# A change to a kernel

A Trainium2 kernel in raw Bass. Each change is traced through the code before it is run; then its result is given, and at the end why.

## The inputs

From the reference program:

~~~python
D_MODEL = 1024
BATCH = 1
SEQ = 256
DEPTH = 2
N_MIXERS = 2
HEAD_DIM = 64
N_HEADS = D_MODEL // HEAD_DIM
ATTN_WIDTH = N_HEADS * HEAD_DIM
ROPE_THETA = 10000.0
NORM_EPS = 1e-6
NSA_KV_HEADS = 2
NSA_GROUP = N_HEADS // NSA_KV_HEADS
NSA_KV_WIDTH = NSA_KV_HEADS * HEAD_DIM
NSA_BRANCHES = 3
CMP_LEN = 32
CMP_STRIDE = 16
CMP_HIDDEN = 256
SLC_LEN = 64
SLC_TOP = 16
WIN_LEN = 512
NSA_IN = ATTN_WIDTH + 6 * NSA_KV_WIDTH + ATTN_WIDTH + NSA_BRANCHES * N_HEADS
SLC_Q_BLOCK = 32
WIN_Q_BLOCK = 128
DIL_PATTERNS = ((128, 1), (512, 4), (2048, 16))
DIL_GROUP_HEADS = (N_HEADS - 2 * (N_HEADS // 3), N_HEADS // 3, N_HEADS // 3)
DIL_IN = 4 * ATTN_WIDTH
DIL_Q_BLOCK = 32
CHUNK = 64
Q_BLOCK = 128
NEG_INF = -1e30
LN_EPS = 1e-5
RMS_EPS = 1e-6
MLA_HEADS = 8
MLA_Q_RANK = 384
MLA_KV_RANK = 256
MLA_NOPE = 64
MLA_ROPE = 32
MLA_V = 64
SWA_HEADS = 8
SWA_KV_HEADS = 2
SWA_WINDOW = 128
SWA_LEFT_CHUNKS = SWA_WINDOW // CHUNK
FOX_HEADS = 8
CK_HEADS = 8
CK_LEFT_CHUNKS = 8
def setup_inputs(seed=0):
    out = dict(first_inputs(seed))
    for name, value in second_inputs(seed + 1).items():
        if name != "x":
            out[name + "_2"] = value
    return out
def setup_inputs(seed=0):
    import zlib
    import numpy as np
    out = dict(_drawn_inputs(seed))
    spreads = {}
    factors = {'norm_g': 4.83,
     'ada_b': 4.11,
     'nsa_pe_k': 8.0,
     'nsa_pe_v': 8.0,
     'nsa_ck_w1': 3.87,
     'nsa_ck_w2': 3.81,
     'ab_q_norm_2': 8.0,
     'ab_kv_norm_2': 8.0,
     'ab_sinks_2': 8.0,
     'cd_rel_bias_2': 7.991}
    for name, (base, spread) in spreads.items():
        noise = np.random.default_rng([zlib.crc32(name.encode()), seed]).standard_normal(out[name].shape)
        drawn = base * np.exp(spread * noise) if base else spread * noise
        out[name] = jnp.asarray(drawn.astype(out[name].dtype))
    for name, factor in factors.items():
        out[name] = (out[name] * factor).astype(out[name].dtype)
    return out
~~~

## The kernel

This version passes the check below. Parts that the changes do not touch are left out, as marked.

~~~python
from contextlib import ExitStack
import numpy as np
import concourse.bass as bass
from concourse import mybir
P = 128
D = 1024
T = 256
NT = T // P
KT = D // P
H = 16
DH = 64
HALF = DH // 2
SLOTS = 2
SLOT = 3072
ADA_W = 512
ADA_K = KT // 2
EARLY = (2, 0, 3, 1)
LATE_BLOCKS = ((0, 4), (0, 5), (1, 2), (1, 3), (1, 0), (1, 1), (1, 4), (1, 5))
LATE_NSA = 6
NSA_C, NSA_W = 8, 358
# ... lines 21 to 23 left out
OUT_C, OUT_W, OUT_K = 4, 512, KT // 2
LATE = len(LATE_BLOCKS)
# ... lines 26 to 58 left out
    def done(self, ins, sem=None):
# ... lines 60 to 69 left out
class Signals:
    def __init__(self, ctx, nc, stage, names):
        self.s = {n: ctx.enter_context(nc.semaphore(f"{stage}_{n}")) for n in names.split()}
# ... lines 73 to 79 left out
def two_stacks(nc, a, out):
    with ExitStack() as ctx:
        def sem(name):
            return ctx.enter_context(nc.semaphore(name))
        def stage(name, names):
            return Signals(ctx, nc, name, names)
        at_byte = [-(-nc.sbuf_base // 32) * 32]
        place = {}
        def sb(name, shape, dt=F32, over=None, skip=0):
            size = -(-4 * int(np.prod(shape[1:])) // 32) * 32
            if over is None:
                place[name] = at_byte[0]
                at_byte[0] += size
                assert at_byte[0] <= nc.sbuf_top, (name, at_byte[0], nc.sbuf_top)
            else:
                place[name] = place[over] + skip
            return nc.alloc_sbuf_tensor_at(name, list(shape), dt, offset=place[name])
# ... lines 97 to 99 left out
        hTh = sb("hTh", [P, KT, T], F32R)
        u = sb("u", [P, NT, 4 * D])
        qT = sb("qT", [P, 8, T])
        kT = sb("kT", [P, 8, T])
        q2T = sb("q2T", [P, 8, T])
        ring = sb("ring", [P, SLOTS, SLOT])
        whi = [sb("whi0", [P, SLOT], F32R), sb("whi1", [P, SLOT], F32R, over="qT")]
        wlo = [sb("wlo0", [P, SLOT], F32R), sb("wlo1", [P, SLOT], F32R, over="qT", skip=4 * SLOT)]
        scr = sb("scr", [P, 4, SW + 2])
        probT = sb("probT", [P, 4, SW])
        hTl = sb("hTl", [P, KT, T], F32R, over="scr")
        hidr = sb("hidr", [P, 2, 256], over="probT", skip=2048)
        sil = sb("sil", [P, 2, T], over="u")
        act = sb("act", [P, 2, T], over="u", skip=4 * 2 * T)
        acth = sb("acth", [P, 2, T], F32R, over="u", skip=8 * 2 * T)
        actl = sb("actl", [P, 2, T], F32R, over="u", skip=12 * 2 * T)
        hT2 = sb("hT2", [P, KT, 2, T], F32R, over="u", skip=16 * 2 * T)
        gsum = sb("gsum", [P, 2, T], over="u", skip=16 * 2 * T + 8 * KT * T)
        oTl = sb("oTl", [P, OUT_K, T], F32R, over="q2T", skip=4 * OUT_K * T)
        out_lo1 = sb("out_lo1", [P, OUT_K * OUT_W], F32R, over="rotk")
        out_hi3 = sb("out_hi3", [P, OUT_K * OUT_W], F32R, over="u")
        out_lo3 = sb("out_lo3", [P, OUT_K * OUT_W], F32R, over="u", skip=24576)
        tab = sb("tab", [P, TAB_W])
        mod0 = sb("mod0", [P, 3 * D])
        cTh = sb("cTh", [P, 5, T], F32R, over="mod0")
        cTl = sb("cTl", [P, 5, T], F32R, over="mod0", skip=4 * 5 * T)
# ... lines 126 to 140 left out
        ones = sb("ones", [P, P])
# ... lines 142 to 153 left out
        G = [ctx.enter_context(nc.psum_tensor(f"G{i}", [P, 512], F32)) for i in range(4)]
        S = [ctx.enter_context(nc.psum_tensor(f"S{i}", [P, 512], F32)) for i in range(2)]
        TB = [ctx.enter_context(nc.psum_tensor(f"T{i}", [P, 512], F32)) for i in range(2)]
        SB = [S, G[0:2]]
# ... lines 158 to 174 left out
        q_gain, kv_gain = small[:, 0:384], small[:, 384:640]
        sinks, forget = small[:, 640:648], small[:, 648:656]
        csil = small[:, 656:656 + KT]
# ... lines 178 to 183 stand in the diff
        sc_flat = kT[:, 4:6, :].rearrange("p a t -> p (a t)")[:, 0:NT * H * NCMP]
        sc = sc_flat.rearrange("p (h n) -> p h n", n=NCMP)
        pcT = kT[0:8 * NCMP, 6:8, :].rearrange("p a t -> p (a t)").rearrange("p (b c) -> p b c", b=4)
        flat = tmp[:].rearrange("p a b -> p (a b)")
        score_cols = kT[:, 6:8, :].rearrange("p a t -> p (a t)")
        landed = [sem(f"slot{i}_landed") for i in range(SLOTS)]
# ... lines 190 to 197 left out
        bias8_free = sem("bias8_free")
        dve_step, act_step, pool_step = sem("dve_step"), sem("act_step"), sem("pool_step")
# ... lines 200 to 206 stand in the diff
        out_ready, shared_ready, item_done = sem("out_ready"), sem("shared_ready"), sem("item_done")
        proj = {n: stage(n, "full taken") for n in ("nsa_in", "dil_in", "ab_in", "uq", "ukv", "cd_in")}
        outp = stage("outp", "full taken")
        ffn = [stage(f"ffn{i}", "gu_hi gu_lo dn_hi dn_lo gu_full gate_sum up_sum silu_done hidden high act_ready tiles alpha_set") for i in range(2)]
        att = stage("att", "scores maxes probs turns turned pv outs")
        nsa_s = stage("nsa", "pos_turned pos_taken cmp_copied cmp_sub cmp_summed kc_ready blocks hidden hidden_act hid_turned hid_taken hid8 kv_full kcT_ready vbd scored cmp_exp cmp_prob cmp_turned cmp_taken cmp_out cmp_added added rot_ready keys_ready gates_exp v_ready")
        dil_s = stage("dil", "rot_ready lse_in lse_out v_ready share gated")
        ab_s = stage("ab", "c_ready nope rot_ready v_ready squared sink_in sink_exp")
        cd_s = stage("cd", "f_in f_exp f_ln f_ready cum aug_ready v_ready")
# ... lines 216 to 224 left out
        for name, count in (("nsa_in", NSA_C), ("w1", 2), ("late", LATE_NSA + 2), ("nsa_out", OUT_C),
                            ("dil_in", 2 * DIL_C), ("late_gate", 2 * (LATE - LATE_NSA)), ("dil_out", OUT_C), ("ab_in", AB_C), ("uq", 1), ("ukv", 1),
# ... lines 227 to 229 left out
            if name not in ("w1", "late", "late_gate"):
# ... lines 231 to 235 left out
        late_item = [first["late"] + i for i in range(LATE_NSA + 2)] + [first["late_gate"] + i for i in range(2 * (LATE - LATE_NSA))]
        def shared_late(c):
            return 2 <= c < LATE_NSA
        def late_part(c, half):
            return 2 * c + half + 1 if c < 2 else c + 3 if c < LATE_NSA else LATE_NSA + 2 * (c - LATE_NSA) + half + 3
        near_raw = [sb("near0", [P, ADA_K, ADA_W], over="wlo0"), sb("near1", [P, ADA_K, ADA_W], over="hTh")]
        near = sb("near", [P, ADA_K, ADA_W], over="whi0")
        w1_early = [u[:, :, 1792:2816].rearrange("p t (k w) -> p t k w", k=4), tok[:].rearrange("p t (k w) -> p t k w", k=4)]
        w1_early_landed = [sem("w1_0_landed"), sem("w1_1_landed")]
        early_raw = [sb(f"early{i}", [P, ADA_K, ADA_W], over=o, skip=s)
                     for i, (o, s) in enumerate([("u", 8192 * q) for q in range(4)] * 2)]
        def out_high(item):
            half = OUT_K * OUT_W // 2
# ... lines 249 to 252 left out
        def out_low(item):
            half = OUT_K * OUT_W // 2
            part = (wlo[0], out_lo1, wlo[1], out_lo3)[item]
            return [part[:, 0:half], part[:, half:2 * half]]
        def out_tile(parts, k):
            return parts[k // 2][:, (k % 2) * OUT_W:(k % 2 + 1) * OUT_W]
        OUT_BANK = ((0, 1), (3, 2))
# ... lines 260 to 269 left out
        def wait_landed(eng, n, more=0):
            eng.wait_ge(landed[n % SLOTS], more * 16 + 16 * (n // SLOTS + 1))
# ... lines 272 to 279 left out
        NSA_OUT_LOW = LATE_NSA - 2 + OUT_QUARTERS - 1
        def split_done(name, item):
            return NSA_OUT_LOW + 2 * APART.index(name) + item + 1 + (1 if name == "cd_out" else 0)
# ... lines 283 to 288 left out
        def released(n):
            if n in late_item:
                return late["part"], late_item.index(n) + 1
# ... lines 292 to 302 left out
                return lo_done, part0[name] + m + 3
            if name in HALVED:
                return lo_done, part0[name] + 2 * m + 2
# ... lines 306 to 312 stand in the diff
            for half in range(half0, 2):
                n = late_item[late_part(c, half) - 1]
                wait_landed(pe, n)
                w = tiles_of(n, ADA_K, ADA_W)
# ... lines 317 to 333 stand in the diff
        SHARED = ("nsa_rot", "dil_rot", "ab_rot", "cd_rot")
        drawn0, drawn_n = {}, 0
        def plan_turn(name, groups, split=False):
            turns[name] = (groups, *turn_n, split)
            turn_n[0] += len(groups)
            turn_n[1] += sum(len(takes) for g, (_, takes) in enumerate(groups) if name not in SHARED or g % 2 == 0)
# ... lines 340 to 350 left out
        def turned_all(name):
            groups, _, t0, l0, split = turns[name]
            return (turn["low"], l0 + len(groups)) if split else (turn["taken"], t0 + sum(len(takes) for _, takes in groups))
# ... lines 354 to 356 left out
        def of_tile(groups, t):
            return [(g, group) for g, group in enumerate(groups) if t is None or g // TILE_GROUPS == t]
# ... lines 359 to 364 left out
        def turn_src(name, g, take):
            rows, cols, dst, n = take
            return turn_bank(name, g)[rows[0]:rows[1], cols[0]:cols[1]].rearrange("p (n c) -> p n c", n=n)[:, :, P - dst.shape[2]:]
        def turn_pe(pe, name, ready=None, tile=None, only=None):
            groups, _, t0, l0, split = turns[name]
            for g, (srcs, takes) in of_tile(groups, tile) if only is None else ((only, groups[only]),):
# ... lines 371 to 375 left out
                elif name not in SHARED and g >= 2 and turn_bank(name, g) is turn_bank(name, g - 2):
                    pe.wait_ge(*((turn["low"], l0 + g - 1) if split else (turn["taken"], t0 + (g - 1) * len(takes))))
                for n, (src, width) in enumerate(srcs):
                    ins = pe.transpose(turn_bank(name, g)[0:width, n * P:(n + 1) * P], src, ident)
                ins.then_inc(turn["turned"], 1)
        def turn_act(act_, name, tile=None, only=None):
            groups, g0 = turns[name][0:2]
            for g, (srcs, takes) in of_tile(groups, tile) if only is None else ((only, groups[only]),):
                if name in SHARED and g % 2 == 1:
                    continue
                act_.wait_ge(turn["turned"], g0 + g + 1)
                for take in takes:
                    act_.copy(take[2], turn_src(name, g, take)).then_inc(turn["taken"], 1)
# ... lines 389 to 394 left out
        def weave_turn(pe, name, k):
            if k >= 2:
                pe.wait_ge(woven["taken"], woven0[name] + k - 1)
            for b, (src, width) in enumerate(woven_groups[name][k][0]):
                ins = pe.transpose(G[3 - k % 2][0:width, b * P:(b + 1) * P], src, ident)
            ins.then_inc(woven["turned"], 1)
        def weave_draw(dve, name, k):
            dve.wait_ge(woven["turned"], woven0[name] + k + 1)
            rows, cols, dst, n = woven_groups[name][k][1][0]
            dve.tensor_copy(dst, G[3 - k % 2][rows[0]:rows[1], cols[0]:cols[1]].rearrange("p (n c) -> p n c", n=n)).then_inc(woven["taken"], 1)
        def turn_low(dve, name, tile=None, only=None):
            groups, _, t0, _, _ = turns[name]
            for g, (srcs, takes) in of_tile(groups, tile) if only is None else ((only, groups[only]),):
                dve.wait_ge(turn["taken"], t0 + g + 1)
                rows, cols, dst, n = takes[0]
# ... lines 410 to 443 left out
        def att_pe(pe, name, behind=None, after=None, bank_free=None):
# ... lines 445 to 460 left out
            for p in range(pairs + 2):
                if p < pairs:
# ... lines 463 to 467 left out
                    for q, k, bank in two:
                        pe.matmul(bank[:, P:SW], q[:, P:T], k[:, 0:T], start=True, stop=True).then_inc(att["scores"], 1)
# ... lines 470 to 487 left out
        def att_dve(dve, tl, name, bias_of, scale_of, take, sink=None, between=None, behind=None):
# ... lines 489 to 491 left out
            for p in range(n // 2 + 2):
                for i in (2 * p, 2 * p + 1):
                    if i < n:
# ... lines 495 to 497 left out
                        s, bank, bias, h = scr[:, i % 4, :], SB[p % 2][i % 2], bias_of(i), i % H
# ... lines 499 to 509 left out
                if sink is not None and 2 * p < n and sink(2 * p) is not None:
                    rows = slice(2 * p, 2 * p + 2)
                    dve.wait_ge(att["maxes"], 2 * (b0 + 2 * p + 2))
                    done(TT(den[:, rows, :], negmax[:, rows, :], over(sinks[:, 2 * p - 8:2 * p - 6], 2, NT), ALU.add), ab_s["sink_in"])
                if p >= 2:
                    dve.wait_ge(att["pv"], b0 + 2 * p - 2)
                    o, jobs_of = att_outs(name, p - 2), slice(2 * p - 4, 2 * p - 2)
                    rows = slice((2 * p - 4) % H, (2 * p - 4) % H + 2)
                    summed = o[:, :, :, DH:DH + 1]
                    if sink is not None and sink(2 * p - 4) is not None:
                        dve.wait_ge(ab_s["sink_exp"], p - 5)
                        summed = den[:, rows, :].unsqueeze(3)
# ... lines 522 to 525 left out
        def att_act(act_, name, sink=lambda i: False, between=None, behind=None):
            n, b0 = len(att_jobs[name]), att_base[name]
            def copies(p):
                for j in (2 * p - 2, 2 * p - 1):
                    act_.wait_ge(att["turns"], b0 + j + 1)
                    if j >= 4:
                        act_.wait_ge(att["pv"], b0 + j - 3)
                    act_.copy(probT[:, j % 4, :], TB[j % 2][:, 0:SW]).then_inc(att["turned"], 1)
            for p in range(n // 2 + 1):
                if p == n // 2 - 1:
                    copies(p)
                for i in (2 * p, 2 * p + 1):
                    if i < n:
                        act_.wait_ge(att["maxes"], 2 * (b0 + i) + 2)
                        h, s = i % H, scr[:, i % 4, :]
                        act_.activation(s[:, 1:1 + P], s[:, 1:1 + P], ACT.Exp, bias=negmax[:, h, 0:1], scale=-1.0).then_inc(att["probs"], 1)
# ... lines 542 to 545 left out
                if p >= 1:
                    if p != n // 2 - 1:
                        copies(p)
                    if sink(2 * p - 2):
                        rows = slice(2 * p - 2, 2 * p)
                        act_.wait_ge(ab_s["sink_in"], p - 4)
                        act_.activation(den[:, rows, :], den[:, rows, :], ACT.Exp).then_inc(ab_s["sink_exp"], 1)
# ... lines 553 to 610 left out
        def _(sp):
            def fetch(n, src, cols):
                if n >= SLOTS:
                    sp.wait_ge(*released(n - SLOTS))
                sp.dma_start(slot_of(n, cols), src).then_inc(landed[n % SLOTS], 16)
            def group(name, srcs, cols):
# ... lines 617 to 619 left out
                if count > 2 * SLOTS:
                    with sp.Fori(1, count // SLOTS) as i:
                        for j in range(SLOTS):
# ... lines 623 to 625 left out
                            sp.dma_start(slot_of(n0 + j, cols), srcs[i * SLOTS + j]).then_inc(landed[(n0 + j) % SLOTS], 16)
# ... lines 627 to 630 left out
            for b, block_of in enumerate(EARLY):
                if b >= 2:
                    sp.wait_ge(early["part"], b - 1)
# ... lines 634 to 641 left out
            for half in range(2):
                at = slice(half * NSA_HALF, (half + 1) * NSA_HALF)
                sp.dma_start(third_raw[:, at], a["nsa_w_in"][2][:, at]).then_inc(landed[0], 16)
            def fetch_w1(i):
                sp.dma_start(w1_early[i], a["cmp_w1"][i].rearrange("p (t k w) -> p t k w", t=2, k=4)).then_inc(w1_early_landed[i], 16)
            for n in range(2, NSA_C):
                if n > 2:
                    fetch(n, a["nsa_w_in"][n], KT * NSA_W)
                if n == 2:
                    sp.wait_ge(early["full"], len(EARLY))
# ... lines 652 to 700 left out
        def _(pool):
            pool.memset(cb[:], 0.0).then_inc(consts_set, 1)
            pool.memset(mhalf[:], -0.5).then_inc(consts_set, 1)
            pool.memset(ones[:], 1.0).then_inc(consts_set, 1)
# ... lines 705 to 769 left out
            def high_quarter(quarter):
                n, w = first["nsa_out"], OUT_K * OUT_W // 4
                if quarter == 0:
                    pool.wait_ge(landed[n % 2], 16 * (n // 2 + 1))
# ... lines 774 to 785 left out
            def split_item(name):
                pool.wait_ge(used, split0[name] - 1)
                for item in range(2):
                    n = first[name] + item
                    pool.wait_ge(landed[n % 2], 16 * (n // 2 + 1))
# ... lines 791 to 854 left out
        def _(pe):
# ... lines 856 to 859 left out
            def gemm_chunk(name, st, m, j, w, n_k=KT, between=None):
                pe.wait_ge(lo_done, m * (2 if name in HALVED else 1) + (part0[name] + 1))
                wh, wl = (part[j % 2][:, 0:n_k * w].rearrange("p (k w) -> p k w", k=n_k) for part in (whi, wlo))
                for t in range(NT):
# ... lines 864 to 870 left out
                    ins.then_inc(st["full"] if t == 0 else used, 1)
# ... lines 872 to 875 left out
            def gemm(name, st, count, w, before, turn_name, ready, banks_free=None, between=None, behind=None):
# ... lines 877 to 894 left out
                chunk_part(0, 0, range(KT)).then_inc(st["full"], 1)
# ... lines 896 to 901 left out
                chunk_part(1, 0, range(turn_after, KT)).then_inc(st["full"], 1)
# ... lines 903 to 918 left out
            def wide(name, st, k0, k_n, w, free):
# ... lines 920 to 922 left out
                for t in range(NT):
                    for half in range(2):
# ... lines 925 to 929 left out
                        ins.then_inc(st["full"] if (t, half) != (1, 1) else used, 1)
# ... lines 931 to 989 left out
            def project_out(i, name, half_ready, all_ready, next_turn, next_ready, early=True):
                l0 = turns[f"o{i}"][3]
                def item(n, t, low_):
                    half, late_half = n // 2, n % 2
                    bank = G[OUT_BANK[half][t]]
# ... lines 995 to 1018 left out
                item(1, 0, 3).then_inc(outp["full"], 1)
                item(2, 0, 3)
                item(3, 0, 3).then_inc(outp["full"], 1)
                item(1, 1, 4).then_inc(outp["full"], 1)
# ... lines 1023 to 1025 left out
                item(3, 1, 4).then_inc(outp["full"], 1)
# ... lines 1027 to 1041 left out
            for b in range(len(EARLY)):
                bank = S[b % 2]
# ... lines 1044 to 1048 left out
                ins.then_inc(early["part"], 1)
# ... lines 1050 to 1055 left out
                pe.wait_ge(early["summed"], b + 1)
                at = EARLY[b] * ADA_W
                pe.matmul(early_bank[b][:], ones[:], mod0[:, at:at + ADA_W], start=True, stop=True).then_inc(early["full"], 1)
# ... lines 1059 to 1067 left out
                if b % 2 == 1:
                    for t in range(NT):
                        pe.wait_ge(early["taken"], 2 * (b // 2) + t + 1)
# ... lines 1071 to 1075 left out
            for m in range(NSA_C):
                if m >= 2:
                    pe.wait_ge(st["taken"], 2 * (m - 1))
                if m < 2:
                    first_products(m, 0, 1).then_inc(st["full"], 1)
# ... lines 1081 to 1131 left out
            def compressed_scores():
                pe.wait_ge(nsa_s["kcT_ready"], 4)
                pe.wait_ge(nsa_s["vbd"], 2)
                for pr in range(H // 2):
                    g, j = pr // 4, pr % 4
                    ins = pe.matmul(G[3][32 * j:32 * j + 32, g * T:(g + 1) * T], kc2[:, g, :], q2T[:, pr, :], start=True, stop=True)
                ins.then_inc(nsa_s["scored"], 1)
            def compressed_scores_turn():
                pe.wait_ge(nsa_s["cmp_copied"], 1)
                for t in range(NT):
                    for g in range(2):
                        at = (2 * t + g) * P
                        ins = pe.transpose(G[3][:, at:at + P], score_cols[:, g * T + t * P:g * T + (t + 1) * P], ident)
# ... lines 1145 to 1156 left out
            def nsa_behind(p):
                if p == 0:
                    wait_turned(pe, "nsa_rot")
                    compressed_kv()
# ... lines 1161 to 1170 stand in the diff
                    if p == 2:
                        pe.wait_ge(nsa_s["cmp_sub"], 1)
# ... lines 1173 to 1191 stand in the diff
                wh, wl = (part[j][:, 0:DIL_K * DIL_W].rearrange("p (k w) -> p k w", k=DIL_K) for part in (whi, wlo))
                for k in range(DIL_K):
                    if t == 0 and k % 2 == 0:
                        pe.wait_ge(lo_done, m * 2 + (part0["dil_in"] + 1 + k // 2))
                    kk, ts = j * DIL_K + k, slice(t * P, (t + 1) * P)
                    ins = split_products(G[2 * block + t][:], hTh[:, kk, ts], hTl[:, kk, ts], wh[:, k, :], wl[:, k, :],
# ... lines 1198 to 1204 left out
            dil_item(1, 1, 0, 0).then_inc(st["full"], 1)
# ... lines 1206 to 1210 left out
            def dil_block(b, block):
                pe.wait_ge(st["taken"], b * 2 - 2)
                for j in range(2):
                    for t in range(NT):
# ... lines 1215 to 1217 left out
                        elif j == 1:
                            ins.then_inc(st["full"], 1)
# ... lines 1220 to 1227 left out
                turn_pe(pe, "dil_rot", rotated, only=g)
            pe.wait_ge(proj["dil_in"]["taken"], 2 * DIL_C)
# ... lines 1230 to 1240 stand in the diff
                if p == 2:
# ... lines 1242 to 1255 stand in the diff
            project_out(1, "dil_out", (out_ready, 3), (out_ready, 4), "x0", norm_tiles(2), early=False)
            def latents_turn():
# ... lines 1258 to 1299 left out
            def decay_behind(m):
                if m == CD_C - 1:
# ... lines 1302 to 1304 left out
                    pe.matmul(S[0][:, 8:16], ones[:], f[:, 0:8], start=False, stop=True).then_inc(cd_s["cum"], 1)
# ... lines 1306 to 1322 left out
        def _(sc_e):
# ... lines 1324 to 1329 left out
            def high(name, q, j, cols, halves=(0, 1)):
                n0, k0 = first[name], split0[name]
                n = n0 + j
                sc_e.wait_ge(landed[n % 2], q * 16 + 16 * (n // 2 + 1))
                early = name in ("dil_in", "ab_in") and isinstance(q, int) and (q, j) == (0, 0)
                if not early and (not isinstance(q, int) or k0 + 2 * q + j >= 2):
                    sc_e.wait_ge(used, q * 2 + (k0 + j - 1))
                raw = third_raw if name == "nsa_in" and (q, j) == (1, 0) else ring[:, n % 2, 0:cols]
                if name in HALVED:
                    for half in halves:
                        if early:
                            sc_e.wait_ge(used, k0 - (1 if (name, half) == ("ab_in", 1) else 2))
                        at = slice(half * cols // 2, (half + 1) * cols // 2)
                        sc_e.copy(whi[(k0 + j) % 2][:, at], raw[:, at]).then_inc(hi_done, 1)
                else:
                    sc_e.copy(whi[(k0 + j) % 2][:, 0:cols], raw).then_inc(hi_done, 1)
            def high_out(name, item, halves=(0, 1)):
                n = first[name] + item
                sc_e.wait_ge(landed[n % 2], 16 * (n // 2 + 1))
                raw, parts = ring[:, n % 2, 0:OUT_K * OUT_W], out_high(item)
                if item in (1, 3):
                    for half in halves:
                        at = half * OUT_K * OUT_W // 2
                        ins = sc_e.copy(parts[half], raw[:, at:at + OUT_K * OUT_W // 2])
                        if item == 3 or half == 1:
                            ins.then_inc(hi_done, 1)
                else:
                    sc_e.copy(whi[1][:, 0:OUT_K * OUT_W], raw).then_inc(hi_done, 1)
            def take_chunk(name, st, q, j, w, silu=False):
                at = q * (2 * w) + j * w
                for t in range(NT):
                    if t == 0:
                        sc_e.wait_ge(st["full"], q * 2 + j + 1)
# ... lines 1363 to 1367 left out
                    else:
                        sc_e.copy(dst, bank_of(name, j, t)[:, 0:w]).then_inc(st["taken"], 1)
# ... lines 1370 to 1413 left out
            def early_high(j, half):
                n, at = first["cd_in"] + j, slice(half * KT * CD_W // 2, (half + 1) * KT * CD_W // 2)
                sc_e.wait_ge(landed[n % 2], 16 * (n // 2 + 1))
# ... lines 1417 to 1420 left out
                sc_e.copy(whi[j][:, at], ring[:, n % 2, at]).then_inc(hi_done, 1)
# ... lines 1422 to 1438 left out
            def take_wide(name, st, at, w, behind=None):
                for t in range(NT):
                    for half in range(2):
                        n = 2 * t + half
                        if n < 3:
                            sc_e.wait_ge(st["full"], n + 1)
                        else:
                            sc_e.wait_ge(used, split0[name] + 1)
                        sc_e.copy(u[:, t, at + half * w:at + (half + 1) * w], G[n][:, 0:w]).then_inc(st["taken"], 1)
                    if behind is not None:
                        behind(t)
            def ffn_act(name, turn_name, st):
                n0, k0 = first[name], split0[name]
                gu, dn = slice(0, 2 * KT * P), slice(2 * KT * P, 3 * KT * P)
                def high_gu(q, b, peeled=False):
                    sc_e.wait_ge(landed[b], q * 16 + 16 * (n0 // 2 + 1))
# ... lines 1455 to 1458 left out
                    sc_e.copy(whi[b][:, gu], ring[:, b, gu]).then_inc(st["gu_hi"], 1)
                def high_dn(q, b):
                    sc_e.wait_ge(used, q * 2 + (k0 + b - 1))
                    sc_e.copy(whi[b][:, dn], ring[:, b, dn]).then_inc(st["dn_hi"], 1)
# ... lines 1463 to 1465 left out
                def high_act(q, b):
                    sc_e.wait_ge(st["hidden"], q * 2 + b + 1)
                    sc_e.copy(acth[:, b, :], act[:, b, :]).then_inc(st["high"], 1)
# ... lines 1469 to 1493 left out
            def nsa_take(m):
# ... lines 1495 to 1498 left out
                for t in range(NT):
                    if t == 0:
                        sc_e.wait_ge(proj["nsa_in"]["full"], m + 1)
                    else:
                        sc_e.wait_ge(used, split0["nsa_in"] + m + 1)
                    bank, lo, hi = G[(m % 2) * 2 + t], max(z_lo, 0), min(z_hi, NSA_W)
                    if lo > 0:
                        sc_e.copy(u[:, t, at:at + lo], bank[:, 0:lo])
                    if hi < NSA_W:
                        sc_e.copy(u[:, t, at + hi:at + NSA_W], bank[:, hi:NSA_W])
                    sc_e.activation(u[:, t, at + lo:at + hi], bank[:, lo:hi], ACT.Silu).then_inc(proj["nsa_in"]["taken"], 1)
            def hidden_act(v):
                sc_e.wait_ge(nsa_s["hidden"], 2 * v + 2)
                sc_e.copy(hidr[:, v, :], S[v][:, 0:256]).then_inc(nsa_s["hidden_act"], 1)
            def first_high(c, half):
                if half == 0:
                    sc_e.wait_ge(w1_early_landed[c], 16)
                else:
                    sc_e.wait_ge(*((w1_early_landed[0], 32), (landed[1], 16))[c])
                at = slice(half * NSA_HALF, (half + 1) * NSA_HALF)
                sc_e.copy(whi[c][:, at], ring[:, c, at]).then_inc(hi_done, 1)
# ... lines 1520 to 1540 left out
            sc_e.copy(peT[:], TB[0][:, 0:32].rearrange("p (v c) -> p v c", v=2)).then_inc(nsa_s["pos_taken"], 1)
# ... lines 1542 to 1560 left out
            def late_copies(p):
                if p == 2:
                    sc_e.wait_ge(nsa_s["cmp_sub"], 1)
                    sc_e.activation(sc[:], sc[:], ACT.Exp).then_inc(nsa_s["cmp_exp"], 1)
# ... lines 1565 to 1572 stand in the diff
                    turn_act(sc_e, "o0", only=0)
                    turn_act(sc_e, "o0", only=1)
                    high_out("nsa_out", 1, (1,))
            def near_scale(c, k):
                if k == 0:
                    sc_e.wait_ge(near_landed[c % 2], 16 * (c // 2))
                    if c > 2:
                        sc_e.wait_ge(item_done, c - 2)
                sc_e.activation(near[:, k, :], near_raw[c % 2][:, k, :], ACT.Copy, scale=cb[:, k, 0:1]).then_inc(near_scaled, 1)
            def near_quarters(i):
                for c in range(2, LATE_NSA):
                    if 0 <= i - 2 * LATE_AT[c] + 4 < ADA_K:
# ... lines 1585 to 1590 stand in the diff
            def dil_high(b, j):
                high("dil_in", b, j, DIL_K * DIL_W)
            def dil_take(b, t, block, silu):
                if t == 0:
                    sc_e.wait_ge(proj["dil_in"]["full"], b + 1)
# ... lines 1596 to 1600 left out
                else:
                    sc_e.copy(dst, G[2 * block + t][:]).then_inc(proj["dil_in"]["taken"], 1)
# ... lines 1603 to 1619 left out
                    dil_high(b, j)
                    dil_take(b - 1, j, (b - 1) % 2, b - 1 >= z_from)
            for t in range(NT):
# ... lines 1623 to 1633 stand in the diff
            att_act(sc_e, "dil", between=lse_weights, behind=dil_copies)
            sc_e.wait_ge(dil_s["share"], 1)
            for g in range(3):
                cols = slice(offs[g] * DH, offs[g + 1] * DH)
                if g == 2:
                    turn_act(sc_e, "o1", only=0)
                    turn_act(sc_e, "o1", only=1)
                    sc_e.wait_ge(dil_s["gated"], 1)
                ins = sc_e.activation(tok[:, 1, cols], tok[:, 1, cols], ACT.Copy, scale=share[:, 1, g:g + 1])
                if g > 0:
                    ins.then_inc(shared_ready, 1)
            project_out(1, "dil_out", "dil")
            def latent_squares():
                sc_e.wait_ge(proj["ab_in"]["taken"], 4)
                for i, (lo, w) in enumerate(((0, 384), (384, 256))):
# ... lines 1649 to 1658 left out
            for t in range(NT):
                sc_e.copy(qcat[:, t, :].rearrange("p (h d) -> p h d", h=8)[:, :, 0:DH],
                         u[:, t, 1536:2304].rearrange("p (h d) -> p h d", h=8)[:, :, 0:DH]).then_inc(ab_s["nope"], 1)
            def keys_nope(t):
                sc_e.wait_ge(proj["ukv"]["taken"], 2 * t + 2)
                sc_e.copy(kcat[:, t, :].rearrange("p (h d) -> p h d", h=8)[:, :, 0:DH],
# ... lines 1665 to 1690 left out
        def _(dve):
# ... lines 1692 to 1707 left out
            def moments(src, t, pieces, layer_norm, eps):
                for c, piece in enumerate(src):
# ... lines 1710 to 1729 left out
            def ada_norm(i, mod, t):
# ... lines 1731 to 1736 left out
                for half, sig in enumerate((norm["half"], norm["ready"])):
# ... lines 1738 to 1763 left out
            def low_out(name, item):
# ... lines 1765 to 1767 left out
                if item == 3:
                    for half in range(2):
                        at = half * OUT_K * OUT_W // 2
                        dve.wait_ge(hi_done, part + half)
                        TT(lo[half], raw[:, at:at + OUT_K * OUT_W // 2], hi[half].bitcast(F32), ALU.subtract).then_inc(lo_done, 1)
                else:
                    dve.wait_ge(hi_done, part)
                    TT(wlo[1][:, 0:OUT_K * OUT_W], raw, whi[1][:, 0:OUT_K * OUT_W].bitcast(F32), ALU.subtract).then_inc(lo_done, 1)
            def project_out(i, name, gatev, between, finish, turn_name, ahead=None):
# ... lines 1777 to 1784 left out
                def evict(n, t, half):
                    dve.wait_ge(outp["full"], 4 * i + n + 1)
# ... lines 1787 to 1905 left out
            def early_sum(b, meanwhile=None):
                dve.wait_ge(early["part"], b + 1)
                part = mod0[:, EARLY[b] * ADA_W:(EARLY[b] + 1) * ADA_W]
                TT(part, part, S[b % 2][:], ALU.add).then_inc(early["summed"], 1)
                if meanwhile is not None:
                    meanwhile()
                dve.wait_ge(early["full"], b + 1)
# ... lines 1913 to 1990 left out
            def compressed_kv():
                dve.wait_ge(nsa_s["kv_full"], 1)
                for g in range(2):
                    for odd in range(2):
                        rows = slice(odd * DH, (odd + 1) * DH)
                        done(dve.tensor_copy(kc2[rows, g, odd * NCMP:(odd + 1) * NCMP], G[3][rows, g * NCMP:(g + 1) * NCMP]), nsa_s["kcT_ready"])
# ... lines 1997 to 1999 left out
            def compressed_max():
# ... lines 2001 to 2004 left out
                for t in range(NT):
                    part = slice(t * H * NCMP, (t + 1) * H * NCMP)
                    turned = G[3][:, t * T:(t + 1) * T].rearrange("p (r w) -> p r w", r=H // 2)[:, :, 0:2 * NCMP]
# ... lines 2008 to 2026 left out
            def take_gated(p, o, summed, r):
                branch, q = 1 + p // (H // 2), p % (H // 2)
                done(dve.reciprocal(r.unsqueeze(3), summed))
# ... lines 2030 to 2040 left out
            def late_steps(i):
                if i % 2 == 1 and i // 2 in LATE_AT:
                    late_sum(dve, LATE_AT.index(i // 2), G[3])
                if i in (27, 29, 31):
                    low_quarter((i - 27) // 2)
            def low_quarter(quarter):
                n, w = first["nsa_out"], OUT_K * OUT_W // OUT_QUARTERS
                dve.wait_ge(*((hi_done, part0["nsa_out"] + 1) if quarter == 3 else (item_done, LATE_NSA - 2 + quarter + 1)))
# ... lines 2049 to 2052 left out
            def woven(p):
                if p == 0:
                    compressed_kv()
                elif p == 1:
                    compressed_max()
                elif p == 3:
                    compressed_prob()
                elif p in OUT_AT:
                    compressed_out(OUT_AT.index(p))
                elif p == 15:
# ... lines 2063 to 2066 left out
                elif p == H:
# ... lines 2068 to 2077 left out
            gate_heads(12, 16, out_ready)
            dve.wait_ge(hi_done, part0["nsa_out"] + 2)
            for half in range(2):
# ... lines 2081 to 2087 stand in the diff
                ada_norm(1, mod1, t)
            def behind_turns(low_of):
                def between(half):
# ... lines 2091 to 2099 left out
            group = [g for g, n in enumerate(group_heads) for _ in range(n)]
            late_sum(dve, LATE_NSA, G[3])
# ... lines 2102 to 2104 left out
            def group_weights(i):
                if i % 2 == 1 and i // 2 in LATE_DIL:
                    late_sum(dve, LATE_NSA + LATE_DIL.index(i // 2), G[3])
# ... lines 2108 to 2111 left out
            def dil_steps(p):
# ... lines 2113 to 2115 left out
                elif p == 7:
# ... lines 2117 to 2124 left out
            def weight_pair(p, summed):
                pair_ = by_pair[:, 2 * p:2 * p + 2, :]
                done(TT(pair_.unsqueeze(3), pair_.unsqueeze(3), summed, ALU.mult))
# ... lines 2128 to 2136 left out
            def take_shared(p, o, summed, r):
                if p >= H // 2 - 2:
                    weight_pair(p, summed)
# ... lines 2140 to 2143 left out
                set_gated(p, o, summed, r, dil_s["gated"] if p == H // 2 - 1 else None)
            dve.wait_ge(proj["dil_in"]["taken"], 2 * DIL_C)
            attention("dil", lambda i: table(f"dil{group[i]}"), take_shared, between=group_weights,
                      behind=dil_steps)
# ... lines 2148 to 2154 stand in the diff
                    low("ab_in", 0, 1, KT * AB_W, (1,))
                squared_var(1, t)
                dve.wait_ge(norm["rstd"], 2 * 2 + t + 1)
                for half, sig in enumerate((norm["half"], norm["ready"])):
# ... lines 2159 to 2170 left out
            for i, (lo, w, gain) in enumerate(latents):
# ... lines 2172 to 2336 left out
~~~

## The check

Each version is built for the chip and then run in the instruction-level simulator with its race detector on. The run must end, and the outputs must be finite and agree with the reference within bounds. A version can fail by a data race, a semaphore race, a deadlock, NaN or inf, wrong values, a read of memory that it has not written, or a refusal by the build. The simulator fills memory that was never written with NaN and refuses most reads of bytes that still belong to an earlier tile. The race detector takes semaphore waits and drains, with what follows from them, as order. Queue order serves between TensorE's matmuls and transposes, except in the row-tile case below; on another engine it does not order a compute instruction's write after an earlier compute instruction's read, whatever the distance. It also counts as data races, when nothing orders them, two engines on one PSUM bank and 32-partition quadrant, reads included; two matmuls from different row tiles of one tiling mode into one bank and quadrant; and two Pool instructions in which different Q7 cores both read or both write the same 16 partitions, the cores being counted from each operand's start partition. A wait on an engine's compute instruction covers its earlier compute instructions. Most reads of SBUF or PSUM bytes last written under another tensor's name are refused, padding included.

## Change 1, to the kernel above

~~~diff
--- before.py
+++ after.py
@@ -178,6 +178,7 @@
         mod1 = bias8
         third_raw = bias8[:, 0:KT * NSA_W]
         squares = glse[:, 7, 0:4]
+        late_rows = sb("late_rows", [P, 2, ADA_W], over="hTh", skip=4 * KT // 2 * T)
         a2 = u[:, 0, 2864:2864 + 4 * T].rearrange("p (v g t) -> p v g t", v=2, g=2)
         blkT = u[:, 1, 2864:2864 + 1024].rearrange("p (v c w) -> p v c w", v=2, c=16)
         vbd = rotk[0:8 * NCMP, :, 512:1024]
@@ -200,7 +201,7 @@
         early_landed = [sem(f"early{m}_landed") for m in range(4)]
         near_landed, near_scaled = [sem("near0_landed"), sem("near1_landed")], sem("near_scaled")
         gains_loaded = sem("gains_loaded")
-        early, late = stage("ada_early", "part summed full taken"), stage("ada_late", "part summed full taken")
+        early, late = stage("ada_early", "part summed full taken"), stage("ada_late", "part summed full taken landed")
         norm = stage("norm", "var rstd ready half resid squared meaned mean centered")
         turn = stage("turn", "turned taken low drawn")
         woven = stage("woven", "turned taken")
@@ -306,7 +307,7 @@
             return lo_done, part0[name] + m + 1
         def branch_out(q):
             return tmp[:, 1, (q % 2) * 256:(q % 2 + 1) * 256].rearrange("p (j t d) -> p j t d", j=2, t=NT)
-        OUT_AT, LATE_AT, LATE_DIL = (6, 8, 10, 12), (2, 4, 7, 9, 11, 13), (-1, 2)
+        OUT_AT, LATE_AT, FULL_AT, LATE_DIL = (6, 8, 10, 12), (2, 4, 7, 9, 11, 13), (9, 13), (-1, 2)
         late_dst = [(mod0 if stack == 0 else mod1)[:, b * ADA_W:(b + 1) * ADA_W] for stack, b in LATE_BLOCKS]
         def late_parts(pe, c, bank):
             half0 = 1 if shared_late(c) else 0
@@ -317,17 +318,26 @@
                 for k in range(ADA_K):
                     ins = pe.matmul(bank[32 * k:32 * k + 32, :], cb[:, half * ADA_K + k, :], w[:, k, :], start=(half == half0), stop=(half == 1))
                 ins.then_inc(late["part"], 1)
-        def late_full(pe, c, bank):
-            pe.wait_ge(late["summed"], c + 1)
-            pe.matmul(bank[:], ones[:], late_dst[c], start=True, stop=True).then_inc(late["full"], 1)
+        LATE_GROUPS = (range(0, 4), range(4, LATE_NSA), range(LATE_NSA, LATE))
+        def late_full(pe, n, bank):
+            pe.wait_ge(late["summed"], LATE_GROUPS[n][-1] + 1)
+            for j, c in enumerate(LATE_GROUPS[n]):
+                ins = pe.matmul(bank[32 * j:32 * j + 32, :], ones[:, 0:32], late_dst[c], start=True, stop=True)
+            ins.then_inc(late["full"], 1)
         def late_sum(dve, c, bank):
             dve.wait_ge(late["part"], late_part(c, 1))
             if shared_late(c):
                 dve.wait_ge(item_done, c - 1)
             dve.tensor_tensor(late_dst[c], late_dst[c], bank[:], ALU.add).then_inc(late["summed"], 1)
-        def late_take(act_, c, bank):
-            act_.wait_ge(late["full"], c + 1)
-            act_.copy(late_dst[c], bank[:]).then_inc(late["taken"], 1)
+        def late_take(act_, n, bank):
+            rows = 32 * len(LATE_GROUPS[n])
+            act_.wait_ge(late["full"], n + 1)
+            act_.copy(late_rows[0:rows, n % 2, :], bank[0:rows, :]).then_inc(late["taken"], 1)
+        def late_spread(act_, n, k):
+            j, i = k // 4, k % 4
+            if k == 0:
+                act_.wait_ge(late["taken"], n + 1)
+            act_.dma_start(late_dst[LATE_GROUPS[n][j]][32 * i:32 * i + 32, :], late_rows[32 * j:32 * j + 32, n % 2, :]).then_inc(late["landed"], 16)
         TILE_GROUPS = D // P // 4
         turns = {}
         turn_n = [0, 0, 0]
@@ -1161,10 +1171,11 @@
                 elif p == 1:
                     compressed_scores()
                 elif p == 5:
-                    pe.wait_ge(late["taken"], 2)
+                    pe.wait_ge(late["summed"], 2)
                     compressed_turn()
                 elif p in OUT_AT:
-                    pe.wait_ge(late["taken"], sum(at < p for at in LATE_AT))
+                    pe.wait_ge(late["summed"], sum(at < p for at in LATE_AT))
+                    pe.wait_ge(late["taken"], sum(at < p for at in FULL_AT))
                     compressed_out(OUT_AT.index(p))
                 elif p in LATE_AT:
                     c = LATE_AT.index(p)
@@ -1173,19 +1184,19 @@
                     else:
                         if p > OUT_AT[0]:
                             pe.wait_ge(nsa_s["cmp_summed"], sum(at < p for at in OUT_AT))
-                        pe.wait_ge(late["taken"], c)
+                        pe.wait_ge(late["summed"], c)
                     late_parts(pe, c, G[3])
                 elif p == H:
                     turn_half(0, 0, out_ready, 1)
             def nsa_after(p):
                 if p == 1:
                     compressed_scores_turn()
-                if p in LATE_AT:
-                    late_full(pe, LATE_AT.index(p), G[3])
+                if p in FULL_AT:
+                    late_full(pe, FULL_AT.index(p), G[3])
             pe.wait_ge(mod1_loaded, 16)
             pe.wait_ge(nsa_s["v_ready"], NT + 1)
             def late_all_taken():
-                pe.wait_ge(late["taken"], LATE_NSA)
+                pe.wait_ge(late["taken"], 2)
             att_pe(pe, "nsa", nsa_behind, nsa_after, late_all_taken)
             project_out(0, "nsa_out", (out_ready, 1), (out_ready, 2), "h1", norm_tiles(1))
             def dil_item(m, j, t, block):
@@ -1230,11 +1241,10 @@
             late_parts(pe, LATE_NSA, G[3])
             for g in range(2, 4):
                 turn_pe(pe, "dil_rot", rotated, only=g)
-            late_full(pe, LATE_NSA, G[3])
             wait_turned(pe, "dil_rot")
             def dil_behind(p):
                 if p == 0:
-                    pe.wait_ge(late["taken"], LATE_NSA + 1)
+                    pe.wait_ge(late["summed"], LATE_NSA + 1)
                 if p < 2:
                     weave_turn(pe, "dil", 2 * p)
                     weave_turn(pe, "dil", 2 * p + 1)
@@ -1242,14 +1252,14 @@
                     pe.wait_ge(woven["taken"], woven0["dil"] + 4)
                 if p in LATE_DIL:
                     c = LATE_NSA + LATE_DIL.index(p)
-                    pe.wait_ge(late["taken"], c)
+                    pe.wait_ge(late["summed"], c)
                     late_parts(pe, c, G[3])
             def dil_after(p):
-                if p in LATE_DIL:
-                    late_full(pe, LATE_NSA + LATE_DIL.index(p), G[3])
+                if p == LATE_DIL[1]:
+                    late_full(pe, 2, G[3])
             pe.wait_ge(dil_s["v_ready"], NT + 1)
             def gate_taken():
-                pe.wait_ge(late["taken"], LATE)
+                pe.wait_ge(late["taken"], 3)
             att_pe(pe, "dil", dil_behind, dil_after, gate_taken)
             keep_busy(2, G[1])
             pe.wait_ge(shared_ready, 1)
@@ -1565,8 +1575,8 @@
                 if p == 5:
                     sc_e.wait_ge(nsa_s["cmp_turned"], 1)
                     sc_e.copy(pcT[:], G[3][0:8 * NCMP, :].rearrange("p (b c) -> p b c", b=4)).then_inc(nsa_s["cmp_taken"], 1)
-                if p in LATE_AT:
-                    late_take(sc_e, LATE_AT.index(p), G[3])
+                if p in FULL_AT:
+                    late_take(sc_e, FULL_AT.index(p), G[3])
                 if p == H:
                     sc_e.wait_ge(hi_done, part0["nsa_out"] + 1)
                     high_out("nsa_out", 1, (0,))
@@ -1585,6 +1595,11 @@
                         near_scale(c, i - 2 * LATE_AT[c] + 4)
             def item_quarters(i):
                 near_quarters(i)
+                for k in (2 * i - 40, 2 * i - 39):
+                    if 0 <= k < 16:
+                        late_spread(sc_e, 0, k)
+                    elif 16 <= k < 24:
+                        late_spread(sc_e, 1, k - 16)
             sc_e.wait_ge(used, split0["nsa_in"] + NSA_C)
             att_act(sc_e, "nsa", between=item_quarters, behind=late_copies)
             project_out(0, "nsa_out", "nsa")
@@ -1623,11 +1638,13 @@
                 dil_take(DIL_C - 1, t, (DIL_C - 1) % 2, True)
             sc_e.activation(gate[:, 0, 0:1], gate[:, 0, 0:1], ACT.Exp)
             turn_act(sc_e, "dil_rot")
-            late_take(sc_e, LATE_NSA, G[3])
             def dil_copies(p):
-                if p in LATE_DIL:
-                    late_take(sc_e, LATE_NSA + LATE_DIL.index(p), G[3])
+                if p == LATE_DIL[1]:
+                    late_take(sc_e, 2, G[3])
             def lse_weights(i):
+                for k in (2 * i - 12, 2 * i - 11):
+                    if 0 <= k < 8:
+                        late_spread(sc_e, 2, k)
                 if i == H - 1:
                     sc_e.wait_ge(dil_s["lse_in"], 1)
                     sc_e.activation(lse[:, 0, :], lse[:, 0, :], ACT.Exp).then_inc(dil_s["lse_out"], 1)
@@ -2081,7 +2098,7 @@
                 at = slice(half * OUT_K * OUT_W // 2, (half + 1) * OUT_K * OUT_W // 2)
                 ins = TT(out_low(1)[half], ring[:, (first["nsa_out"] + 1) % SLOTS, at], out_high(1)[half].bitcast(F32), ALU.subtract)
             ins.then_inc(lo_done, 1)
-            dve.wait_ge(late["taken"], LATE_NSA)
+            dve.wait_ge(late["landed"], 64 * LATE_NSA)
             def norm_1(t):
                 if t == 1:
                     low("dil_in", 0, 1, DIL_K * DIL_W, (1,))
@@ -2148,7 +2165,7 @@
             turn_low(dve, "o1", only=0)
             share_group(2)
             turn_low(dve, "o1", only=1)
-            dve.wait_ge(late["taken"], LATE)
+            dve.wait_ge(late["landed"], 64 * LATE)
             g_final = next_vec()
             def norm_2(t):
                 if t == 1:
~~~

### Trace

1. Hunks in order.
- `late_rows`: new SBUF tensor [128, 2, 512] fp32 over `hTh`, skip 4·KT//2·T = 4096.
- `late` gains semaphore `landed`.
- `FULL_AT = (9, 13)`.
- `late_full`, `late_take`, `late_spread`: row-grouped matmuls of 32 columns into bank G[3], a copy to `late_rows`, and ACT-queue DMAs into `late_dst`.
- PE nsa_behind/after: waits on `taken` become waits on `summed`; `late_all_taken` waits for taken 2.
- PE dil: `late_full(LATE_NSA)` removed; group 2 goes after p == 2.
- ACT: takes at FULL_AT, spreads in `item_quarters` and `lse_weights`.
- DVE: `landed` waits 64·6 and 64·14.

2. Constants. `LATE_BLOCKS` has 8 entries, so LATE = 8 and LATE_NSA = 6. Groups are range(0,4), range(4,6), range(6,8), of sizes 4, 2, 2. DVE waits 64·6 = 384 and 64·8 = 512 (the 14 in step 1 is wrong; LATE is 8). Spreads: group 0 k 0..15, group 1 k 0..7, group 2 k 0..7, so 16 + 8 = 24 DMAs = 384, then 8 more = 512. The counts match, and each wait asks for the total issued so far, so no partial fill can satisfy it.

3. Spread indices. In `item_quarters(i)`, k = 2i−40, 2i−39: i = 20 gives 0, 1; i = 27 gives 14, 15; i = 28 gives 16, 17; i = 31 gives 22, 23. H = 16 and the nsa jobs reach i = 31, since `late_steps` uses `i in (27, 29, 31)` and `p == 15` is a pair index. If `between` is called for every i up to at least 31, all 24 are issued. In dil, k = 2i−12: i = 6 gives 0, 1; i = 9 gives 6, 7.

4. Does the take come before its spread on ACT? In `att_act`, behind(p) is called within pair p in omitted lines 542 to 545 or nearby. Group 0 is taken at p = 9, group 1 at p = 13. `late_spread(0, 0)` comes at i = 20, in pair 10, after behind(9). Group 1's k = 0 is at i = 28, in pair 14, after behind(13). Group 2 is taken at p = 2, and its spread is at i = 6, in pair 3. Each `taken` wait is therefore for an earlier ACT instruction on the same queue, and it can be met.

5. Do the DMAs read finished rows? `act_.wait_ge(late["taken"], n + 1)` stands at k = 0; later k are issued behind it on the same sequencer. Ordered.

6. Sums. `late_sum` runs for LATE_AT items at i odd with i//2 in LATE_AT = (2,4,7,9,11,13): c = 0..5. Group 0 needs summed ≥ 4, c = 3 at pair 9. `late_full` at nsa_after(9) follows `late_parts(3)` in nsa_behind(9). Group 1 needs 6, at pair 13. Both can be met. Group 2 needs 8, c = 7 at LATE_DIL[1] = 2. c = 6 is from the call before `dil_rot`'s end. LATE_DIL[0] = −1 is never a pair p ≥ 0; LATE_NSA + 0 is handled explicitly. Good.

7. Bank G[3] between. Previously `taken` kept G[3] from being overwritten; now a parts bank is read only by DVE `late_sum`. Before the next user, PE waits `summed` of the count: p == 5 waits 2. With LATE_AT = (2, 4) below 5, that is the right number. For OUT_AT p = 6: summed 2; p = 8: (2,4,7) → 3; p = 10: 4, and taken sum(at < 10 over 9, 13) = 1; p = 12: summed 5, taken 1. For LATE_AT p = 11 (c = 4): summed 4, no taken wait, but p = 10 already waited taken 1. p = 13: c = 5, after p = 12. p = 9: c = 3, summed 3 and `cmp_summed` 2. After p = 13 `late_all_taken` waits taken 2. G[3] is guarded.

8. PE to PE inside p = 9: `late_full` writes G[3] after DVE read it, by `summed` ≥ 4. It writes rows 32j by column tiles with lhsT `ones[:, 0:32]`, K = 128, M = 32. These are different column tiles, not row tiles, in different quadrants. `start=True` per quadrant clears only its own quadrant. The Trainium skill's PSUM page confines the zero region to the bank times the quadrants written. Legal.

9. The mathematics. Previously ones[128×128] summed `late_dst` over the partitions into all 128 rows. Now 32 rows hold the same sum, and four DMAs copy the 32 rows to each quarter of `late_dst`. Same values; source [32, 512], destination [32, 512].

10. WAR of the spread on `late_dst`: PE reads `late_dst[c]` in `late_full`, ACT's take waits `full`, and the DMA waits `taken`. The DVE write in `late_sum` precedes by `summed`. Ordered.

11. `late_rows` over `hTh`: bytes. hTh is KT·T·4 = 8192 B; skip 4096; late_rows is 2·512·4 = 4096, so it fills the second half exactly. `near1` also lies over hTh: [P, ADA_K = 4, 512]·4 = 8192 B, the whole of hTh. Does near1 still hold live data at take 0 (p = 9)?

12. `near_raw[c % 2]`: odd c uses near1. Shared c are 2..5: c = 3 and c = 5 use near1. `near_scale(c, k)` is at i − 2·LATE_AT[c] + 4 = k: c = 3: LATE_AT 9, i = 14..17; c = 5: LATE_AT 13, i = 22..25. The wait is `near_landed[c % 2] ≥ 16·(c//2)`: c = 3 → 16, c = 5 → 32. So a second DMA into near1 lands between i = 17 and i = 22, and is read at i = 22..25 for all four k. Each k is 2048 bytes: k = 2, 3 occupy bytes 4096..8191, exactly `late_rows`.

13. Does `late_take(0)` at p = 9 write those bytes while c = 5's block is there? Group 0 writes n % 2 = 0, bytes 4096..6143, which is near1 k = 2. It is written on ACT in pair 9 (i = 18, 19), and the spread DMAs read it at i = 20..27. Near1's second fetch may be issued on SP once c = 3 has been scaled (`near_scaled` count, in omitted SP lines); the diff shows no SP hunk, so the fetch has no wait on `late["landed"]` or `taken`. It must land before i = 22, since ACT waits 32 there, while spreads k = 4..15 are issued at i = 22..27.

14. Could the fetch wait for something later? ACT at i = 22 blocks on near_landed 32, before spread k = 4 is issued in the same `item_quarters(22)`, where `near_quarters(i)` comes first. So the near DMA always lands before spread k = 4 onward, and those spreads read row bytes overwritten by near1 k = 2. Question: is near1's scale schedule truly this? `for c in range(2, LATE_NSA): if 0 <= i - 2 * LATE_AT[c] + 4 < ADA_K` gives 22..25 for c = 5. Yes.

15. Naming: the near1 fetch rewrites these bytes under `near1`; spreads k ≥ 4 read `late_rows`. Conversely, if the fetch lands before take 0, near_scale(5, 2) at i = 24 reads bytes last written as `late_rows`. In either order one read meets the other tensor's bytes, a refusal. The race detector also sees near's DMA write against the ACT copy and spread reads unordered, unless SP's unseen wait orders it.

16. Is there any unseen wait that orders the pair? SP's omitted lines likely wait for `near_scaled`, whose increments after c = 3 come at i = 17, before take 0. No printed line ties SP to `taken` at p = 9. Even such an order would leave the lost rows. Group 1's slot, bytes 6144..8191, is taken at p = 13 (i = 26, 27) after scaling ends at i = 25. Group 2 sits during dil, when `dil_item` reads `hTh`; the `proj["dil_in"]["taken"]` wait ends those before.

17. Forecast: the fatal place is `late_rows[.., 0, ..]` against the c = 5 near1 fetch. Two first symptoms compete: the race between SP's DMA and ACT's copy or spread, and the refused read under another name. The refused read is certain on every schedule: if the fetch lands after the take, spread k = 4 reads `near1` bytes; if before, near_scale(5, 2) reads `late_rows` bytes. The race depends on an SP wait in left-out lines, but is the close second. The refused read is favoured.

Verdict before the run: it reads memory that it has not written, or goes out of bounds (chance of passing: 5 in 100).

### Result

The version failed with a data race.

~~~text
RaceCondition: Single-core race (core 0)
WRITE(late_rows_108) without proper synchronization with prior op WRITE(near1_110) that updates near1_landed to 32, but this WRITE only waited on near1_landed >= 16. The prior op is SDMA packets on HWDGE queue of SP (qSPDynamicHW) engines 0,1,2,3,4,5,6,7,8,9,10,11,12,13,14,15 (#33 on engine 0).
Prior Instruction I-179 :  SP DMACopy wait:S[near_scaled]>=8 out=[dt.float32@near1_110_set:[[2048, 128], [1, 2048]]] in=[dt.float32@in_ada_w1_set+524288:[[4096, 128], [1, 2048]]] queue=qSPDynamicHW mode=Copy oob_is_err=True cce_op=AluOpType.bypass single_packet=False ant_dge_precooked=True  update:S[near1_landed]+=16
Current Instruction I-5050 : ACT TensorCopy wait:S[ada_late_full]>=1 out=[dt.float32@late_rows_108_set:[[1024, 128], [1, 512]]] in=[dt.float32@G3_set:[[512, 128], [1, 512]]]  update:S[ada_late_taken]++1
~~~

## Trying a fix

Steps 13 to 15 found it. I-179 refills `near1` after `near_scaled` 8, raising `near1_landed` to 32; I-5050 writes `late_rows` having waited only for 16. The rows need bytes outside `near1`. The last 4096 bytes of `wlo0`, behind `near0`'s 8192, fit them.

~~~diff
--- before.py
+++ after.py
@@ -179,5 +179,5 @@
         third_raw = bias8[:, 0:KT * NSA_W]
         squares = glse[:, 7, 0:4]
-        late_rows = sb("late_rows", [P, 2, ADA_W], over="hTh", skip=4 * KT // 2 * T)
+        late_rows = sb("late_rows", [P, 2, ADA_W], over="wlo0", skip=4 * ADA_K * ADA_W)
         a2 = u[:, 0, 2864:2864 + 4 * T].rearrange("p (v g t) -> p v g t", v=2, g=2)
         blkT = u[:, 1, 2864:2864 + 1024].rearrange("p (v c w) -> p v c w", v=2, c=16)
~~~

`wlo0` has 12288 bytes; `near0`, the output halves and the dil parts end at 8192. ACT's `used` wait before `att_act` puts the takes behind the last `nsa_in` reads of the tail. DVE's `landed` waits likely precede the `ab_in` parts that refill it. The risks are a left-out tensor over this tail, an earlier `ab_in` write, or a second fault in the spreads. The printed layout favours a pass. Chance of passing: 77 in 100.

The patched version failed with a data race.

~~~text
RaceCondition: Single-core race (core 0)
WRITE(wlo0_60) without proper synchronization with prior op READ(late_rows_108) that updates ada_late_landed to 64, but this WRITE only waited on ada_late_landed >= 0. The prior op is SDMA packets on HWDGE queue of Activation (qActDynamicHW) engines 0,1,2,3,4,5,6,7,8,9,10,11,12,13,14,15 (#15 on engine 0).
Prior Instruction I-5063 : ACT DMACopy out=[dt.float32@mod0_77_set+296960:[[3072, 32], [1, 512]]] in=[dt.float32@late_rows_108_set:[[1024, 32], [1, 512]]] queue=qActDynamicHW mode=Copy oob_is_err=True cce_op=AluOpType.bypass single_packet=False ant_dge_precooked=False  update:S[ada_late_landed]+=16
Current Instruction I-5173 : ACT TensorCopy wait:S[slot1_landed]>=160 out=[dt.float32r@wlo0_60_set+2048:[[3072, 128], [1, 1024]]] in=[dt.float32@ring_57_set+4096:[[6144, 128], [1, 1024]]]  update:S[hi_done]++1
~~~

### A second try, on top of the first

The first fault is gone; the patch fell short, since the tail has another user. I-5173 is ACT's `high_out("nsa_out", 1, (1,))`, writing `wlo0` from element 2048, byte 8192, for 1024 elements. I-5063, a group 0 spread, may still read there, and ACT waited for no `ada_late_landed`. By p == H all 24 spreads are likely issued, so a wait for 64 · 6 = 384 there orders the write. Group 2 meets the same slip: Pool's `split_item` likely writes item 1 of `dil_out` there during the dil attention, held by `used` and its landing. Its rows need another home. `near1` and the `dil_in` products have left `hTh` by then, so its second half serves, with a wait for 512 before the `o1` turns in case they refill it.

~~~diff
--- before.py
+++ after.py
@@ -179,5 +179,7 @@
         third_raw = bias8[:, 0:KT * NSA_W]
         squares = glse[:, 7, 0:4]
-        late_rows = sb("late_rows", [P, 2, ADA_W], over="wlo0", skip=4 * ADA_K * ADA_W)
+        late_rows = [sb(f"late_rows{n}", [P, ADA_W], over=o, skip=s)
+                     for n, (o, s) in enumerate((
+                         ("wlo0", 4 * ADA_K * ADA_W), ("wlo0", 4 * (ADA_K + 1) * ADA_W), ("hTh", 2 * KT * T)))]
         a2 = u[:, 0, 2864:2864 + 4 * T].rearrange("p (v g t) -> p v g t", v=2, g=2)
         blkT = u[:, 1, 2864:2864 + 1024].rearrange("p (v c w) -> p v c w", v=2, c=16)
@@ -333,10 +335,10 @@
             rows = 32 * len(LATE_GROUPS[n])
             act_.wait_ge(late["full"], n + 1)
-            act_.copy(late_rows[0:rows, n % 2, :], bank[0:rows, :]).then_inc(late["taken"], 1)
+            act_.copy(late_rows[n][0:rows, :], bank[0:rows, :]).then_inc(late["taken"], 1)
         def late_spread(act_, n, k):
             j, i = k // 4, k % 4
             if k == 0:
                 act_.wait_ge(late["taken"], n + 1)
-            act_.dma_start(late_dst[LATE_GROUPS[n][j]][32 * i:32 * i + 32, :], late_rows[32 * j:32 * j + 32, n % 2, :]).then_inc(late["landed"], 16)
+            act_.dma_start(late_dst[LATE_GROUPS[n][j]][32 * i:32 * i + 32, :], late_rows[n][32 * j:32 * j + 32, :]).then_inc(late["landed"], 16)
         TILE_GROUPS = D // P // 4
         turns = {}
@@ -1583,4 +1585,5 @@
                     turn_act(sc_e, "o0", only=0)
                     turn_act(sc_e, "o0", only=1)
+                    sc_e.wait_ge(late["landed"], 64 * LATE_NSA)
                     high_out("nsa_out", 1, (1,))
             def near_scale(c, k):
@@ -1651,4 +1654,5 @@
             att_act(sc_e, "dil", between=lse_weights, behind=dil_copies)
             sc_e.wait_ge(dil_s["share"], 1)
+            sc_e.wait_ge(late["landed"], 64 * LATE)
             for g in range(3):
                 cols = slice(offs[g] * DH, offs[g + 1] * DH)
~~~

The wait for 384 puts the `wlo0` write behind every spread of groups 0 and 1, and group 2 leaves the tail before `dil_out` needs it. Both waits ask for totals of DMAs that ACT itself issued earlier, 24 and then 8 more, so no deadlock is expected. The risks are left-out: a read of `hTh` during or just after the dil attention, or another early write to it. Chance of passing: 72 in 100.

The patched version passed the check.

The pass confirms that the rows may lie in `wlo0`'s tail and `hTh`'s second half, though the patched version was not run on a chip. It cures both races. The first try's "the output halves and the dil parts end at 8192" was false: I-5173 writes from 8192. Pool's use of the tail and an `o1` refill of `hTh` were guesses, never tested alone.

## Why change 1 failed

The deciding rule is that two writes to the same bytes must be ordered one way or the other. Where a DMA's write comes first, that order can rest on a wait for the DMA's full count, made by the later writer or by something that it is ordered after. The Trainium skill's DMA page says that only the full semaphore increment shows that data has landed.

Before the change `late_take` copied G[3] back into `late_dst[c]`, so nothing but `near1` stood on these bytes of `hTh` at that time, and `near_scaled` was enough to protect a refill. ACT asks for `near1`'s second landing only at `near_scale(5, 0)`, i = 22, after the take of pair 9.

A chip would be harmed in either order (not run): a late DMA overwrites rows awaiting spreading, and an early one has its k = 2 weights replaced before i = 24.

The second fault has the reverse rule: an engine may rewrite bytes that a DMA reads once it is ordered after the DMA's completion count. ACT's queue order does not supply that, since issuing the spread does not finish its read. The wait for 384 does.

The trace in hindsight. Steps 11 to 15 reached the cause, but step 17 misranked the symptom: "The refused read is certain on every schedule", with the race made to depend on an SP wait.

Step 15 had already set out the unordered pair. The take writes in pair 9, while the reads it foresaw come later, at i = 22 or i = 24, so the two writes clash first. A `near_scaled` wait on SP orders ACT's c = 3 scales before the DMA; it cannot order the DMA before the take. ACT's `16 * (c // 2)` wait asks for 32 at i = 18 too, but there on `near0`'s semaphore.

Step 14 says spreads from k = 4 read overwritten bytes; that holds only if the DMA lands after the take, as step 15 then admits. The 64·14 of step 1 was false, as step 2 noted at once.

To carry over. When a new buffer overlays a DMA prefetch target, find what orders the new writer against that DMA, such as a wait on its landing count, before asking about later reads: an unordered write to the shared bytes can be reported first, as here.
